# A change to a kernel

A Trainium2 kernel in raw Bass. Each change is traced through the code before it is run; then its result is given, and at the end why.

## The inputs

From the reference program:

~~~python
D_MODEL = 2048
BATCH = 1
SEQ = 512
DEPTH = 1
DEC_BATCH = 8
DEC_SEQ = 4
PAST_LEN = 2048
PAGE_SIZE = 128
MIX_WIDTH = D_MODEL
GLA_HEADS = 4
GLA_DV = (MIX_WIDTH // 2) // GLA_HEADS
GLA_DK = GLA_DV // 2
GLA_GATE_RANK = 16
GLA_TAU = 16.0
GLA_CHUNK = 64
GLA_QK_W = GLA_HEADS * GLA_DK
GLA_V_W = GLA_HEADS * GLA_DV
SWA_HEADS = 8
SWA_HD = (MIX_WIDTH // 2) // SWA_HEADS
SWA_W = SWA_HEADS * SWA_HD
SWA_PATTERNS = ((128, 1), (512, 4), (2048, 16))
SWA_MAX_WINDOW = 2048
D_FF = 5632
CONV_W = 3
EPS = 1e-6
IN_SIZES = (GLA_QK_W, GLA_QK_W, GLA_V_W, GLA_V_W, GLA_GATE_RANK, SWA_W, SWA_W, SWA_W)
IN_COLS = sum(IN_SIZES)
kernel_name = "hybrid_gla_dilated_swa_convffn_step"
F32 = jnp.float32
_drawn_inputs = setup_inputs
def setup_inputs(seed: int = 0) -> dict:
    key = jax.random.key(seed)
    ks = jax.random.split(key, 20)
    w_past = min(SWA_MAX_WINDOW, PAST_LEN)
    nrm = lambda k, shape: jax.random.normal(k, shape, F32)
    return {
        "x_prompt": nrm(ks[0], (BATCH, SEQ, D_MODEL)),
        "x_sample": nrm(ks[1], (DEC_BATCH, DEC_SEQ, D_MODEL)),
        "state_gla": nrm(ks[2], (DEPTH, DEC_BATCH, GLA_HEADS, GLA_DK, GLA_DV)),
        "cache_swa_k": nrm(ks[3], (DEPTH, DEC_BATCH, w_past, SWA_HEADS, SWA_HD)),
        "cache_swa_v": nrm(ks[4], (DEPTH, DEC_BATCH, w_past, SWA_HEADS, SWA_HD)),
        "state_ffn_conv": nrm(ks[5], (DEPTH, DEC_BATCH, CONV_W - 1, 2 * D_FF)),
        "g_attn_norm": 1.0 + 0.02 * nrm(ks[6], (DEPTH, D_MODEL)),
        "w_in": nrm(ks[7], (DEPTH, D_MODEL, IN_COLS)) * D_MODEL ** -0.5,
        "w_gate_up": nrm(ks[8], (DEPTH, GLA_GATE_RANK, GLA_QK_W)) * GLA_GATE_RANK ** -0.5,
        "b_gate": 0.1 * nrm(ks[9], (DEPTH, GLA_QK_W)),
        "g_gla_norm": 1.0 + 0.02 * nrm(ks[10], (DEPTH, GLA_V_W)),
        "w_out": nrm(ks[11], (DEPTH, MIX_WIDTH, D_MODEL)) * MIX_WIDTH ** -0.5,
        "g_ffn_norm": 1.0 + 0.02 * nrm(ks[12], (DEPTH, D_MODEL)),
        "w_up": nrm(ks[13], (DEPTH, D_MODEL, 2 * D_FF)) * D_MODEL ** -0.5,
        "w_conv": nrm(ks[14], (DEPTH, CONV_W, 2 * D_FF)) * CONV_W ** -0.5,
        "b_conv": 0.02 * nrm(ks[15], (DEPTH, 2 * D_FF)),
        "w_down": nrm(ks[16], (DEPTH, D_FF, D_MODEL)) * D_FF ** -0.5,
        "g_final": 1.0 + 0.02 * nrm(ks[17], (D_MODEL,)),
    }
def setup_inputs(seed=0):
    import zlib
    import numpy as np
    out = dict(_drawn_inputs(seed))
    spreads = {}
    factors = {'g_gla_norm': 6.993, 'g_ffn_norm': 2.938, 'b_conv': 4.219, 'g_final': 2.822}
    for name, (base, spread) in spreads.items():
        noise = np.random.default_rng([zlib.crc32(name.encode()), seed]).standard_normal(out[name].shape)
        drawn = base * np.exp(spread * noise) if base else spread * noise
        out[name] = __import__('jax').numpy.asarray(drawn.astype(out[name].dtype))
    for name, factor in factors.items():
        out[name] = (out[name] * factor).astype(out[name].dtype)
    return out
~~~

## The kernel

This version passes the check below. Parts that the changes do not touch are left out, as marked.

~~~python
import math
import concourse.bass as bass
import numpy as np
from concourse import mybir
F32 = mybir.dt.float32
F32R = mybir.dt.float32r
ACT = mybir.ActivationFunctionType
ALU = mybir.AluOpType
P = 128
D = 2048
KT = D // P
SEQ, NB, NQ = 512, 8, 4
SAMP = NB * NQ
T = SEQ + SAMP
HALF = T // 2
HEADS, HD = 8, 128
GH, DK, DV = 4, 128, 256
CH = 64
NCH = SEQ // CH
RANK = 16
TAU = 16.0
DFF = 5632
FT = DFF // P
GT = 4
NG = FT // GT
PAST = 2048
EPS = 1e-6
SCALE = float(HD) ** -0.5
UNIT = 2048
C_QA, C_KA, C_VA, C_GA, C_ZA = 0, 512, 1024, 2048, 3072
C_QB = C_ZA + RANK
C_KB, C_VB = C_QB + 1024, C_QB + 2048
IN_COLS = C_VB + 1024
U_GLA = 3 * HEADS
U_OUT = U_GLA + 6 * GH
U_FFN = U_OUT + KT
PAIR = 2 * GT
DOWN = 4
NEAR = 512
FAR = (PAST - NEAR) // 16
NKEY = NEAR + 4 * FAR + SAMP
NEG = -1.0e30
CHUNK_ROWS = 146
COPIES = (PAST - NQ) // CHUNK_ROWS
def at(c, it=None, k=0):
    return c if it is None else it * k + c
class Order:
    def __init__(self, eng, sem):
        self.eng, self.sem, self.base, self.n = eng, sem, 0, 0
    def mark(self, ins):
        ins.then_inc(self.sem, 1)
        self.n += 1
    def wait(self):
        self.eng.wait_ge(self.sem, self.base + self.n)
    def enter(self, it, per):
        self.start = self.base + self.n
        self.base, self.n, self.per = it * per + self.start, 0, per
    def leave(self, times):
        assert self.n == self.per, (self.n, self.per)
        self.base, self.n = self.start + times * self.per, 0
def build(nc, A, O):
    base = (nc.sbuf_base + 31) // 32 * 32
    end = 229344
    def place(name, shape, dt, off):
        n = int(np.prod(shape[1:])) * 4
        assert base + off + n <= end, (name, base + off + n - end)
        return nc.alloc_sbuf_tensor_at(name, shape, dt, offset=base + off), off + (n + 31) // 32 * 32
# ... lines 68 to 71 left out
    HB, o = place("residual", [P, KT * T], F32, o)
    RAW, WH, WL = [None, None], [None, None], [None, None]
# ... lines 74 to 77 left out
    o_za = o
    ZA, o = place("gate_rank", [RANK, T], F32, o)
    ACC, _ = place("square_sum", [P, T], F32, o_za)
    RN, o = place("inv_rms", [P, T], F32, o)
# ... lines 82 to 85 left out
    GZ, o = place("g_final", [P, KT], F32, o)
    GG, o = place("g_gla", [P, 2 * GH], F32, o)
    BG, o = place("b_gate", [P, GH], F32, o)
    SM, o = place("stats", [P, 24], F32, o)
    o_scr = o
# ... lines 91 to 94 left out
    SP_, o = place("probs", [P, 1280], F32, o)
    o_pt = o
    PT, o = place("probs_t", [P, 4, SEQ], F32, o)
    TABP, o = place("bias_prompt", [P, SEQ], F32, o)
    TABS, o = place("bias_sample", [SAMP, NKEY], F32, o)
    o_kt = o
    KTH, o = place("k_t_high", [P, NKEY - SAMP], F32R, o)
    KTL, o = place("k_t_low", [P, NKEY - SAMP], F32R, o)
    SS, o = place("probs_sample", [SAMP, NKEY], F32, o)
    PTS, o = place("probs_sample_t", [P, 9, SAMP], F32, o)
    QP, o = place("q_padded", [P, NB * (2 * SAMP + NQ)], F32R, o)
    OT, o = place("mixed_rows", [P, 2, P], F32, o)
    KR, VR = [None, None], [None] * 4
    VR[2], r = place("v_cache_rows2", [P, 8, HD], F32, o_pt)
    VR[3], r = place("v_cache_rows3", [P, 8, HD], F32, r)
    assert r - o_pt <= 4 * SEQ * 4
    r = o_hb
    for s in range(2):
        KR[s], r = place(f"k_rows{s}", [P, 8, HD], F32, r)
        VR[s], r = place(f"v_cache_rows{s}", [P, 8, HD], F32, r)
    assert r - o_hb <= 8 * T * 4
    o = o_kt
    ZRAW, o = place("za_raw", [P, KT, RANK], F32, o)
    ZZ, o = place("za_parts", [P, KT, 2 * SAMP], F32R, o)
    o = o_att
    QD, o = place("q_decayed", [P, T], F32, o)
    KD, o = place("k_decayed", [P, T], F32, o)
    EA, o = place("tmp_a", [P, T], F32, o)
    EB, o = place("tmp_b", [P, T], F32, o)
    o_la = o
    KN, o = place("k_to_end_rows", [P, 5, DK], F32, o)
    LA, _ = place("log_decay", [P, T], F32, o_la)
    GVN, o = place("gla_v_rows", [P, 5, DV], F32, o)
    ST, o = place("states", [P, NCH, DV], F32, o)
    S0, o = place("states_sample", [P, NB, DV], F32, o)
    VM, o = place("v_masked", [SAMP, 4, DV], F32, o)
    RESET, o = place("chunk_starts", [P, T], F32, o)
    PM, o = place("causal_pair", [P, P], F32, o)
    SMK, o = place("causal_sample", [SAMP, SAMP], F32, o)
    RM, o = place("row_of_sample", [SAMP, NB], F32, o)
    WG, o = place("w_gate", [RANK, DK], F32, o)
    ET, o = place("decay_total", [P, 16], F32, o)
    AT = KD
    o = o_scr
    AH, AL = [None, None], [None, None]
    for s in range(2):
        AH[s], o = place(f"act_high{s}", [P, GT, T], F32R, o)
        AL[s], o = place(f"act_low{s}", [P, GT, T], F32R, o)
    UW = 2 + SEQ + NB * 6
    CW = UW - 2
    UA, o = place("u_gate", [P, UW], F32, o)
    UV, o = place("u_value", [P, UW], F32, o)
    o_c = o
    CA, o = place("conv_gate", [P, CW], F32, o)
    CV, o = place("conv_value", [P, CW], F32, o)
    XR = [None, None]
    XR[0], o2 = place("x_again0", [P, T], F32, o_c)
    XR[1], o2 = place("x_again1", [P, T], F32, o2)
    assert o2 <= o
    SQ, o = place("squares", [P, T], F32, o)
    PR = SQ
    WC, o = place("w_conv", [P, 3, 2 * FT], F32, o)
    BC, o = place("b_conv", [P, 2 * FT], F32, o)
    CI = [None, None]
    CI[0], o = place("conv_in0", [P, 2, GT, 16], F32, o)
    CI[1], o = place("conv_in1", [P, 2, GT, 16], F32, o)
    CO = [None, None]
    CO[0], o = place("conv_out0", [P, 2, GT, 18], F32, o)
    CO[1], o = place("conv_out1", [P, 2, GT, 18], F32, o)
    bank = [nc.alloc_psum_tensor(n, [P, 512], F32) for n in ("bSA", "bSB", "bO", "bZ", "bT0", "bT1", "bPA", "bPB")]
    SA, SB, BO, BZ, T0, T1, PA, PB = bank
    PJ = [PA, PB]
    def sem(name):
        return nc.alloc_semaphore(name)
    raw_ready = [sem("raw_ready0"), sem("raw_ready1")]
    x_in, ga_in, consts_in, za_in = [sem(f"x_in{i}") for i in range(4)], sem("ga_in"), sem("consts_in"), sem("za_in")
    hi_done, lo_done = sem("hi_done"), sem("lo_done")
    xh_done, xl_done, sq_done = sem("xh_done"), sem("xl_done"), sem("sq_done")
    zs_done = sem("zs_done")
    sums_done, ms_done, sqrt_done, rn_done = sem("sums_done"), sem("ms_done"), sem("sqrt_done"), sem("rn_done")
    za_half, za_done = sem("za_half"), sem("za_done")
    half_done, half_read = sem("half_done"), sem("half_read")
# ... lines 177 to 188 left out
    qp_zero = sem("qp_zero")
    scratch_free, gconst_in, wg_in, s0_in = sem("scratch_free"), sem("gconst_in"), sem("wg_in"), sem("s0_in")
    z_done, z_read, e_done = sem("z_done"), sem("z_read"), sem("e_done")
    qd_done, kd_done, ke_done, dt_done, la_done = sem("qd_done"), sem("kd_done"), sem("ke_done"), sem("dt_done"), sem("la_done")
    gv_turned, gv_done = sem("gv_turned"), sem("gv_done")
    at_done, at_read, kn_turned, kn_done = sem("at_done"), sem("at_read"), sem("kn_turned"), sem("kn_done")
    inc_done, state_done, o_done, sqg_done = sem("inc_done"), sem("state_done"), sem("o_done"), sem("sqg_done")
    vm_done, us_done, ss_done = sem("vm_done"), sem("us_done"), sem("ss_done")
    sq2_done, gsum_done, gms_done, gsqrt_done = sem("sq2_done"), sem("gsum_done"), sem("gms_done"), sem("gsqrt_done")
    silu_done, mix_done, state_stored, sstate_stored = sem("silu_done"), sem("mix_done"), sem("state_stored"), sem("sstate_stored")
    mh_done, ml_done, xr_in = sem("mh_done"), sem("ml_done"), [sem("xr_in0"), sem("xr_in1")]
    hsq_done, acc_done = sem("hsq_done"), sem("acc_done")
# ... lines 201 to 205 left out
    y_done, out_stored, copied = sem("y_done"), sem("out_stored"), sem("copied")
    passed = sem("passed")
    act_own, dve_own, pool_own = sem("act_own"), sem("dve_own"), sem("pool_own")
    def w_cols(w, col):
        return w.rearrange("(k p) n -> p k n", p=P)[:, :, bass.ds(col, P) if not isinstance(col, int) else slice(col, col + P)]
    def raw3(s):
        return RAW[s][:, :].rearrange("p (k n) -> p k n", k=KT)
    def raw4(s):
        return RAW[s][:, :].rearrange("p (k n) -> p k n", k=GT)
    def hb(tile, lo=0, n=T):
        start = tile * T + lo
        return HB[:, start:start + n] if isinstance(tile, int) else HB[:, bass.ds(start, n)]
    def samples(ap):
        return ap.rearrange("p (b i) -> p b i", i=NQ)
    def addition(ch):
        j = (ch // 2) % 2
        return [T0, T1, BO, BZ][2 * (ch % 2) + ch // 4][:, j * DV:(j + 1) * DV]
    SQUARED = (0, 0, 2, 5, 7)
    MIX_ORDER, READY = [*range(8, KT), *range(8)], KT - 2
    POFF = [0, 128, 384, 768]
# ... lines 226 to 228 left out
    def _(sp):
        def load_unit(src, dst, c, it=None, k=0):
            if c >= 2:
                sp.wait_ge(lo_done, at(c - 1, it, k))
            sp.dma_start(dst(c % 2), src).then_inc(raw_ready[c % 2], 16)
        def copy_cache(kv, b, j):
            name = "cache_swa_k" if kv == 0 else "cache_swa_v"
            oname = "k_sample" if kv == 0 else "v_sample"
            n = CHUNK_ROWS * HEADS * HD
            row = HEADS * HD
            def flat(ap, first):
                v = ap.rearrange("b r h d -> b (r h d)")
                v = v[b:b + 1] if isinstance(b, int) else v[bass.ds(b, 1)]
                lo = first * row
                return v[:, lo:lo + n].rearrange("b (s m) -> (b s) m", s=16)
            sp.dma_start(flat(O[oname], j * CHUNK_ROWS), flat(A[name], NQ + j * CHUNK_ROWS)).then_inc(copied, 16)
        def head_of(ap, b, r0, n, h, pat, **kw):
            v = ap[b, r0:r0 + n]
            v = v[:, h:h + 1, :] if isinstance(h, int) else v[:, bass.ds(h, 1), :]
            return v.rearrange(pat, **kw)
        def load_near(name, dst, b, h, s):
            near = head_of(A[name], b, PAST - NEAR, NEAR, h, "(p j) h d -> p j (h d)", j=4)
            sp.dma_start(dst[:, 0:4, :], near).then_inc(s, 16)
        def load_far(name, dst, b, h, s):
            far = head_of(A[name], b, 0, PAST - NEAR, h, "(a r) h d -> a r (h d)", r=16)[:, 0:4, :]
            sp.dma_start(dst[0:FAR, 4:8, :], far).then_inc(s, 16)
        sp.dma_start(GA[:, :], A["g_attn"]).then_inc(ga_in, 16)
        sp.dma_start(ZRAW[:, :, :], A["w_in"].rearrange("(k p) n -> p k n", p=P)[:, :, C_ZA:C_ZA + RANK]).then_inc(za_in, 16)
        for i in range(4):
            sp.dma_start(HB[:, :].rearrange("p (k t) -> p k t", k=KT)[:, 4 * i:4 * i + 4, :],
                         A["x_t"][:, 4 * i:4 * i + 4, :]).then_inc(x_in[i], 16)
        w_in = A["w_in"]
        for c, col in enumerate((C_QB, C_KB, C_VB, C_QB + P, C_KB + P, C_VB + P)):
            load_unit(w_cols(w_in, col), raw3, c)
            if c == 1:
                for dst, name in ((ONES, "ones"), (IDENT, "ident"), (GF, "g_ffn"), (GZ, "g_final"), (GG, "g_gla"), (BG, "b_gate")):
                    sp.dma_start(dst[:, :], A[name]).then_inc(consts_in, 16)
        sp.wait_ge(sums_done, 2)
        def swa_loads(h, hc, it, cols):
            def k_rows(b):
                n = 8 * hc + b - 1
                if n > 0:
                    sp.wait_ge(k_turned, at(n, it, 16))
                load_near("cache_swa_k", KR[b % 2], b, h, k_in[b % 2])
                load_far("cache_swa_k", KR[b % 2], b, h, k_in[b % 2])
            def v_rows(b):
                n = 16 * hc + 2 * (b - 4)
                if b in (2, 3):
                    sp.wait_ge(pv_done, at(hc + 1, it, 2))
                for i, load in enumerate((load_near, load_far)):
                    if n >= 0 and b not in (2, 3):
                        sp.wait_ge(pvs_done, at(n + i + 1, it, 32))
                    load("cache_swa_v", VR[b % 4], b, h, [vnear_in, vfar_in][i][b % 4])
# ... lines 282 to 292 left out
            for b in range(5, NB):
                k_rows(b)
            for b in range(4, NB):
                v_rows(b)
            load_unit(w_cols(w_in, cols[2]), raw3, u + 2, it, 6)
        def next_cols(h):
            return [h * P + (c + 2 * P) for c in (C_QB, C_KB, C_VB)]
# ... lines 300 to 306 left out
        swa_loads(7, 7, None, [C_VA + P, C_GA, C_GA + P])
        with sp.Fori(0, GH - 1) as it:
            cols = [it * P + (C_QA + P), it * P + (C_KA + P), it * DV + (C_VA + DV),
                    it * DV + (C_VA + DV + P), it * DV + (C_GA + DV), it * DV + (C_GA + DV + P)]
            j = 0
            for i, col in enumerate(cols):
                load_unit(w_cols(w_in, col), raw3, U_GLA + 6 + i, it, 6)
                for _ in range(3 if i < 2 else 2):
                    copy_cache(1, it, j)
                    j += 1
            assert j == COPIES
        w_out = A["w_out"]
        for m in range(3):
            load_unit(w_cols(w_out, m * P), raw3, U_OUT + m)
        def load_x(m, mc, it=None):
            if mc >= 2:
                sp.wait_ge(half_read, at(2 * (U_OUT + mc - 2) + 2, it, 8))
            sp.dma_start(XR[mc % 2][:, :], A["x_t"][:, bass.ds(m, 1), :].rearrange("p o t -> p (o t)")
                         if it is not None else A["x_t"][:, m, :]).then_inc(xr_in[mc % 2], 16)
        sp.wait_ge(mix_done, 2 * GH)
        sp.wait_ge(state_stored, 16 * GH)
        sp.wait_ge(sstate_stored, 16 * GH)
        sp.dma_start(WC[:, :, :], A["w_conv"]).then_inc(conv_in, 16)
        sp.dma_start(BC[:, :], A["b_conv"]).then_inc(conv_in, 16)
        load_x(0, 0)
        load_x(1, 1)
        with sp.Fori(0, 3) as it:
            for i in range(4):
                load_unit(w_cols(w_out, it * 4 * P + (3 + i) * P), raw3, U_OUT + 3 + i, it, 4)
                load_x(it * 4 + (2 + i), 2 + i, it)
                for j in range([0, 4, 8, 11][i], [4, 8, 11, 14][i]):
                    copy_cache(0, it, j)
        load_unit(w_cols(w_out, 15 * P), raw3, U_OUT + 15)
        load_x(14, 14)
        load_x(15, 15)
        w_up, w_down = A["w_up"], A["w_down"].rearrange("(n k p) m -> n p k m", k=GT, p=P)
        cin = A["conv_in"].rearrange("p (s n) x -> p s n x", s=2)
        def up_units(g, c, it=None, k=0, after=None):
            for j in range(GT):
                for s in range(2):
                    col = (s * FT + j) * P
                    col = g * (GT * P) + col
                    load_unit(w_cols(w_up, col), raw3, c + 2 * j + s, it, k)
                    if after:
                        after(2 * j + s)
        def down_units(g, c, it=None, k=0, after=None):
            for m in range(DOWN):
                src = w_down[g] if isinstance(g, int) else w_down[bass.ds(g, 1)].rearrange("o p k m -> (o p) k m")
                load_unit(src[:, :, m * 512:(m + 1) * 512], raw4, c + m, it, k)
                if after:
                    after(PAIR + m)
# ... lines 358 to 362 left out
                def after(k, p=p):
                    n = p * (PAIR + DOWN) + k
                    if n < COPIES:
                        copy_cache(0, it + 3, n)
                    if n >= 2 * (PAIR + DOWN) - COPIES:
                        copy_cache(1, it + 3, n - (2 * (PAIR + DOWN) - COPIES))
                g = it * 2 + (1 + p)
                sp.wait_ge(conv_done, it * (2 * PAIR) + (PAIR if p else 1))
                sp.dma_start(CI[(1 + p) % 2][:, :, :, :], cin[:, :, bass.ds(g * GT, GT), :]).then_inc(ci_in[(1 + p) % 2], 16)
                up_units(g, c, it, 2 * (PAIR + DOWN), after)
                down_units(it * 2 + p, c + PAIR, it, 2 * (PAIR + DOWN), after)
        down_units(NG - 1, U_FFN + NG * PAIR + (NG - 1) * DOWN)
        for i in range(4):
            sp.wait_ge(y_done, 4 * i + 4)
            sp.dma_start(O["y_t"][:, 4 * i:4 * i + 4, :],
                         HB[:, 4 * i * T:(4 * i + 4) * T].rearrange("p (k t) -> p k t", k=4)).then_inc(out_stored, 16)
        sp.wait_ge(out_stored, 16 * 4)
        sp.wait_ge(copied, 16 * 2 * NB * COPIES)
    @block.tensor
    def _(pe):
        def mm3(out, w_h, w_l, x_h, x_l, first, last):
            pe.matmul(out, w_h, x_h, start=first, stop=False)
            pe.matmul(out, w_h, x_l, start=False, stop=False)
            return pe.matmul(out, w_l, x_h, start=False, stop=last)
        def sums(src, banks=PJ):
            for x in range(2):
                ins = pe.matmul(banks[x][:, 0:HALF], ONES[:, :], src[:, x * HALF:(x + 1) * HALF], start=True, stop=True)
                ins.then_inc(sums_done, 1)
        def steps(x, c, lo, hi, it=None, k=0):
            if lo == 0 and x == 0:
                pe.wait_ge(lo_done, at(c + 1, it, k))
            if lo == 0 and c >= 1:
                pe.wait_ge(half_read, at(2 * c + x - 1, it, 2 * k))
            s = c % 2
            for kt in range(lo, hi):
                w = slice(kt * P, (kt + 1) * P)
                t = slice(x * HALF, (x + 1) * HALF)
                ins = mm3(PJ[x][:, 0:HALF], WH[s][:, w], WL[s][:, w], XH[:, kt, t], XL[:, kt, t], kt == 0, kt == KT - 1)
            if hi == KT:
                ins.then_inc(half_done, 1)
        def project(x, c, it=None, k=0):
            steps(x, c, 0, KT, it, k)
        def both_halves(banks, c, order, x_h, x_l, ready, lo, hi, done):
            s = c % 2
            for n in range(lo, hi):
                pe.wait_ge(ready, n + 1)
                w = slice(order[n] * P, (order[n] + 1) * P)
                for x in range(2):
                    t = slice(x * HALF, (x + 1) * HALF)
                    ins = mm3(banks[x][:, 0:HALF], WH[s][:, w], WL[s][:, w], x_h[:, order[n], t], x_l[:, order[n], t], n == 0, n == KT - 1)
                    if n == KT - 1:
                        ins.then_inc(done, 1)
        def first_out(lo, hi):
            both_halves(PJ, U_OUT, MIX_ORDER, XH, XL, ml_done, lo, hi, half_done)
        def part(u, lo, hi, it, k):
            while lo < hi:
                x, n = (lo // KT) % 2, lo % KT
                end = min(KT, n + hi - lo)
                steps(x, u + lo // (2 * KT), n, end, it, k)
                lo += end - n
        def turn(out, in_, n):
            return pe.transpose(out, in_, IDENT[0:n, 0:n])
# ... lines 425 to 442 left out
            def n(per, c):
                return at(per * hc + c, it, 2 * per)
# ... lines 445 to 465 left out
            def turn_keys(b):
                pe.wait_ge(k_in[b % 2], at(32 * (4 * hc + b // 2 + 1), it, 32 * 8))
                for j in range(4):
                    turn(T0[:, j * P:(j + 1) * P], KR[b % 2][:, j, :], P)
                for j in range(4):
                    ins = turn(T1[:, j * FAR:(j + 1) * FAR], KR[b % 2][0:FAR, 4 + j, :], FAR)
                ins.then_inc(k_turned, 1)
# ... lines 473 to 523 left out
        def gla_head(it, c, last):
            def n(per, d):
                return at(per * c + d, it, per)
            u = U_GLA + 3 + 6 * c
            g0, g1 = GRP[:, 0], GRP[:, 1]
            pe.wait_ge(wg_in, n(16, 16))
            pe.wait_ge(za_done, 2)
            pe.wait_ge(half_read, at(2 * u, it, 12))
            pe.matmul(T0[:, 0:SEQ], WG[:, :], ZA[:, 0:SEQ], start=True, stop=True)
            pe.matmul(T1[:, 0:SAMP], WG[:, :], ZA[:, SEQ:T], start=True, stop=True).then_inc(z_done, 1)
            project(0, u, it, 6)
            project(1, u, it, 6)
            def turn_v(src):
                for j in range(4):
                    turn(BO[:, j * P:(j + 1) * P], src[:, j * P:(j + 1) * P], P)
                turn(T1[0:SAMP, 0:P], src[:, SEQ:T], P).then_inc(gv_turned, 1)
# ... lines 540 to 579 left out
            for w in range(2):
                dv = slice(w * P, (w + 1) * P)
                o_ = T0[:, w * SAMP:(w + 1) * SAMP]
                pe.matmul(o_, GVN[0:SAMP, 4, dv], AT[0:SAMP, SEQ:T], start=w == 0, stop=True, skip_group_check=True)
                for b in range(NB):
                    cols = slice(b * NQ, (b + 1) * NQ)
                    ins = pe.matmul(o_[:, cols], S0[:, b, dv], QD[:, SEQ + b * NQ:SEQ + (b + 1) * NQ], start=False, stop=True, skip_group_check=True)
            ins.then_inc(o_done, 1)
            if not last:
                project(1, u + 3, it, 6)
            else:
                pe.wait_ge(lo_done, U_OUT + 1)
                pe.wait_ge(half_read, 2 * U_OUT)
                first_out(0, 7)
            def sample_adds(i):
                pe.wait_ge(vm_done, n(2, i + 1))
                for b in range(4):
                    dst = [T1, BO][b // 2]
                    ins = pe.matmul(dst[:, (b % 2) * DV:(b % 2 + 1) * DV], KN[0:SAMP, 4, :], VM[:, b, :], start=True, stop=True)
                ins.then_inc(us_done, 1)
            sample_adds(0)
            pe.wait_ge(sq2_done, n(1, 1))
            pe.matmul(BZ[:, 0:SEQ], ONES[:, :], EA[:, 0:SEQ], start=True, stop=True)
            pe.wait_ge(ss_done, n(2, 1))
            pe.matmul(T1[:, 0:SAMP], ONES[:, :], EA[:, SEQ:T], start=True, stop=True).then_inc(gsum_done, 1)
            if not last:
                project(0, u + 4, it, 6)
            else:
                first_out(7, READY)
            pe.wait_ge(gms_done, n(2, 2))
            sample_adds(1)
            if not last:
                project(1, u + 4, it, 6)
                project(0, u + 5, it, 6)
                project(1, u + 5, it, 6)
        with pe.Fori(0, GH - 1) as it:
            gla_head(it, 0, False)
        gla_head(None, GH - 1, True)
        first_out(READY, KT)
        project(0, U_OUT + 1)
        project(1, U_OUT + 1)
# ... lines 621 to 671 left out
    def _(act):
        own = Order(act, act_own)
        def hi(c, it=None, k=0, ffn=None):
            act.wait_ge(raw_ready[c % 2], at(16 * (c // 2 + 1), it, 8 * k))
            if ffn is not None:
                act.wait_ge(fhalf_done, at(ffn, it, 96))
            elif c >= 2:
                act.wait_ge(half_done, at(2 * c - 2, it, 2 * k))
            act.activation(WH[c % 2][:, :], RAW[c % 2][:, :], ACT.Copy).then_inc(hi_done, 1)
        def square(lo_, hi_):
            for k in range(lo_, hi_):
                act.wait_ge(xl_done, k + 1)
                act.activation(hb(k), hb(k), ACT.Square).then_inc(sq_done, 1)
        act.wait_ge(za_in, 16)
        act.wait_ge(qp_zero, 2)
        act.activation(ZZ[:, :, 0:RANK], ZRAW[:, :, :], ACT.Copy).then_inc(zs_done, 1)
        act.wait_ge(ga_in, 16)
        for i in range(4):
# ... lines 690 to 701 left out
            def n(per, c):
                return at(per * hc + c, it, 2 * per)
# ... lines 704 to 731 left out
        act.wait_ge(scratch_free, 1)
        act.wait_ge(gconst_in, 16 * 4)
        def mixed_high(lo, hi):
            act.wait_ge(half_done, 2 * U_OUT)
            act.wait_ge(mix_done, hi - 8)
            for k in MIX_ORDER[lo:hi]:
                act.activation(XH[:, k, :], hb(k), ACT.Copy).then_inc(mh_done, 1)
        def gla_head(it, c, last):
            def n(per, d):
                return at(per * c + d, it, per)
            u = U_GLA + 3 + 6 * c
            g = GRP[:, 1]
            act.wait_ge(z_done, n(1, 1))
            bg = BG[:, c:c + 1] if it is None else BG[:, bass.ds(it, 1)]
            act.activation(LA[:, 0:SEQ], T0[:, 0:SEQ], ACT.Identity, bias=bg).then_inc(z_read, 1)
            act.activation(LA[:, SEQ:T], T1[:, 0:SAMP], ACT.Identity, bias=bg).then_inc(z_read, 1)
            act.wait_ge(z_read, n(2, 2))
            own.mark(act.activation(EA[:, :], LA[:, :], ACT.Abs))
            own.wait()
            own.mark(act.activation(EB[:, :], EA[:, :], ACT.Exp, scale=-1.0))
            own.wait()
            act.activation(EA[:, :], EB[:, :], ACT.Ln, bias=1.0).then_inc(e_done, 1)
            hi(u + 1, it, 6)
            act.wait_ge(la_done, n(1, 1))
            act.activation(EB[:, :], LA[:, :], ACT.Exp, scale=1.0 / TAU).then_inc(e_done, 1)
            act.activation(EA[:, :], LA[:, :], ACT.Exp, scale=-1.0 / TAU).then_inc(e_done, 1)
            own.mark(act.activation(ET[:, 0:NCH], LA[:, 0:SEQ].rearrange("p (c t) -> p c t", t=CH)[:, :, CH - 1], ACT.Exp, scale=1.0 / TAU))
            act.activation(ET[:, 8:16], samples(LA[:, SEQ:T])[:, :, NQ - 1], ACT.Exp, scale=1.0 / TAU).then_inc(e_done, 1)
            act.wait_ge(dt_done, n(2, 2))
            act.activation(EB[:, :], EB[:, :], ACT.Exp, scale=1.0 / TAU).then_inc(e_done, 1)
            def v_rows(w):
                act.wait_ge(gv_turned, n(2, w + 1))
                dv = slice(w * P, (w + 1) * P)
                act.activation(GVN[:, 0:4, dv], BO[:, :].rearrange("p (j d) -> p j d", j=4), ACT.Copy).then_inc(gv_done, 1)
                act.activation(GVN[0:SAMP, 4, dv], T1[0:SAMP, 0:P], ACT.Copy).then_inc(gv_done, 1)
            v_rows(0)
            hi(u + 2, it, 6)
            act.wait_ge(kn_turned, n(1, 1))
            act.activation(KN[:, 0:4, :], T0[:, :].rearrange("p (j d) -> p j d", j=4), ACT.Copy).then_inc(kn_done, 1)
            act.activation(KN[0:SAMP, 4, :], T1[0:SAMP, 0:P], ACT.Copy).then_inc(kn_done, 1)
            v_rows(1)
            hi(u + 3, it, 6)
            act.wait_ge(half_read, at(2 * u + 6, it, 12))
            for w in range(2):
                act.activation(g[:, 1 + w, :], g[:, 1 + w, :], ACT.Silu).then_inc(silu_done, 1)
            if last:
                mixed_high(0, READY)
            hi(u + 4, it, 6)
            act.wait_ge(o_done, n(1, 1))
            act.activation(EA[:, 0:SEQ], SA[:, 0:SEQ], ACT.Square).then_inc(sqg_done, 1)
            act.activation(EA[:, SEQ:T], T0[:, 0:SAMP], ACT.Square).then_inc(sqg_done, 1)
            act.activation(EB[:, 0:SEQ], SB[:, 0:SEQ], ACT.Square).then_inc(sqg_done, 1)
            act.activation(EB[:, SEQ:T], T0[:, SAMP:2 * SAMP], ACT.Square).then_inc(sqg_done, 1)
            if not last:
                hi(u + 5, it, 6)
            act.wait_ge(gms_done, n(2, 2))
            act.activation(EB[:, :], EB[:, :], ACT.Sqrt).then_inc(gsqrt_done, 1)
            if not last:
                hi(u + 6, it, 6)
        with act.Fori(0, GH - 1) as it:
            own.enter(it, 3)
            gla_head(it, 0, False)
            own.leave(GH - 1)
        gla_head(None, GH - 1, True)
        act.wait_ge(mix_done, 2 * GH)
        mixed_high(READY, KT)
        def out_step(c, it=None, k=0):
            m = c - U_OUT
            if m:
                hi(c + 1, it, k)
            act.wait_ge(half_read, at(2 * c + 2, it, 2 * k))
            if m:
                act.wait_ge(acc_done, at(m + 1, it, k))
            act.activation(SQ[:, :], hb(m if it is None else it * k + m), ACT.Square).then_inc(hsq_done, 1)
        out_step(U_OUT)
        out_step(U_OUT + 1)
        with act.Fori(0, 7) as it:
            for i in range(2):
                out_step(U_OUT + 2 + i, it, 2)
        for k in range(KT):
            act.activation(XH[:, k, :], hb(k), ACT.Copy, scale=GF[:, k:k + 1]).then_inc(fh_done, 1)
        def used(c):
            if c < PAIR:
                return 2 * (c + 1)
            r, i = divmod(c - PAIR, PAIR + DOWN)
            return 16 + 48 * r + (2 * (i + 1) if i < PAIR else 16 + 8 * (i - PAIR + 1))
        def next_hi(c, it=None):
            i = c - U_FFN
            if i == 0:
                act.wait_ge(raw_ready[(c + 1) % 2], 16 * ((c + 1) // 2 + 1))
                act.wait_ge(half_done, 2 * U_FFN)
                act.activation(WH[(c + 1) % 2][:, :], RAW[(c + 1) % 2][:, :], ACT.Copy).then_inc(hi_done, 1)
            else:
                hi(c + 1, it, 24, ffn=used(i - 1))
        def up_post(g, gc, j, s, f, it=None):
            t = 2 * (GT * gc + j) + s
            act.wait_ge(fhalf_read, at(f + 2, it, 96))
            U, C = (UA, CA) if s == 0 else (UV, CV)
# ... lines 830 to 871 left out
    def _(dve):
        own = Order(dve, dve_own)
        def lo(c, it=None, k=0):
            dve.wait_ge(hi_done, at(c + 1, it, k))
            dve.tensor_tensor(WL[c % 2][:, :], RAW[c % 2][:, :], WH[c % 2][:, :].bitcast(F32), ALU.subtract).then_inc(lo_done, 1)
        def mean_inv(rn_n, banks=PJ):
            dve.wait_ge(sums_done, 2 * rn_n)
            for x in range(2):
                dve.tensor_scalar(RN[:, x * HALF:(x + 1) * HALF], banks[x][:, 0:HALF], 1.0 / D, EPS, ALU.mult, ALU.add).then_inc(ms_done, 1)
            dve.wait_ge(sqrt_done, rn_n)
            dve.reciprocal(RN[:, :], RN[:, :]).then_inc(rn_done, 1)
            dve.wait_ge(rn_done, rn_n)
        def read_half(dst, x, scale, c, it=None, k=0):
            dve.wait_ge(half_done, at(2 * c + x + 1, it, 2 * k))
            t = slice(x * HALF, (x + 1) * HALF)
            dve.scalar_tensor_tensor(dst[:, t], PJ[x][:, 0:HALF], scale, RN[:, t], ALU.mult, ALU.mult).then_inc(half_read, 1)
        def add_squares(lo_, hi_):
            for k in range(max(lo_, 1), hi_):
                dve.wait_ge(sq_done, k + 1)
                if k > 1:
                    own.wait()
                ins = dve.tensor_tensor(ACC[:, :], hb(0) if k == 1 else ACC[:, :], hb(k), ALU.add)
                if k == KT - 1:
                    ins.then_inc(acc_done, 1)
                else:
                    own.mark(ins)
        dve.wait_ge(zs_done, 1)
        dve.tensor_tensor(ZZ[:, :, SAMP:SAMP + RANK], ZRAW[:, :, :], ZZ[:, :, 0:RANK].bitcast(F32), ALU.subtract).then_inc(zs_done, 1)
        dve.wait_ge(ga_in, 16)
        for i in range(4):
# ... lines 902 to 910 left out
        for x in range(2):
# ... lines 912 to 915 left out
            own.wait()
            dve.tensor_tensor(ZA[:, t], ZA[:, t], RN[0:RANK, t], ALU.mult).then_inc(za_done, 1)
        for u in range(3):
            read_half(GRP[:, 0, u], 0, SCALE if u == 0 else 1.0, u)
# ... lines 920 to 923 left out
            def n(per, c):
                return at(per * hc + c, it, 2 * per)
# ... lines 926 to 998 left out
        dve.wait_ge(scratch_free, 1)
        dve.wait_ge(gconst_in, 16 * 4)
        def mixed_low(lo, hi):
            for i in range(lo, hi):
                k = MIX_ORDER[i]
                dve.wait_ge(mh_done, i + 1)
                dve.tensor_tensor(XL[:, k, :], hb(k), XH[:, k, :].bitcast(F32), ALU.subtract).then_inc(ml_done, 1)
        def gla_head(it, c, last):
            def n(per, d):
                return at(per * c + d, it, per)
# ... lines 1009 to 1013 left out
            own.wait()
            dve.tensor_tensor_scan(LA[:, :], RESET[:, :], LA[:, :], 0.0, ALU.mult, ALU.add).then_inc(la_done, 1)
            read_half(g1[:, 0], 0, 1.0, u, it, 6)
            dve.wait_ge(e_done, n(5, 2))
# ... lines 1018 to 1020 left out
            def left(ap, width):
                v = ap.rearrange("p (c t) -> p c t", t=width)
                return v, v[:, :, width - 1:width]
            v, tot = left(LA[:, 0:SEQ], CH)
            dve.tensor_tensor(EB[:, 0:SEQ].rearrange("p (c t) -> p c t", t=CH), tot.broadcast_to([P, NCH, CH]), v, ALU.subtract).then_inc(dt_done, 1)
            v, tot = left(LA[:, SEQ:T], NQ)
            dve.tensor_tensor(samples(EB[:, SEQ:T]), tot.broadcast_to([P, NB, NQ]), v, ALU.subtract).then_inc(dt_done, 1)
            dve.tensor_tensor(KD[:, :], g0[:, 1], EA[:, :], ALU.mult).then_inc(kd_done, 1)
            read_half(g1[:, 0], 1, 1.0, u, it, 6)
# ... lines 1030 to 1033 left out
            dve.tensor_tensor(AT[:, 0:SEQ].rearrange("p (j t) -> p j t", t=P), SA[:, :].rearrange("p (j t) -> p j t", t=P),
                              PM[:, :].unsqueeze(1).broadcast_to([P, 4, P]), ALU.mult).then_inc(at_read, 1)
            dve.tensor_tensor(AT[0:SAMP, SEQ:T], SB[0:SAMP, 0:SAMP], SMK[:, :], ALU.mult).then_inc(at_read, 1)
            lo(u + 2, it, 6)
            read_half(g1[:, 1], 0, 1.0, u + 1, it, 6)
            def masked(i):
                for b in range(4):
                    ins = dve.tensor_scalar(VM[:, b, :], GVN[0:SAMP, 4, :], RM[:, 4 * i + b:4 * i + b + 1], None, ALU.mult)
                ins.then_inc(vm_done, 1)
# ... lines 1043 to 1049 left out
            for ch in range(NCH):
# ... lines 1051 to 1053 left out
                else:
                    dve.wait_ge(state_done, n(8, ch))
                    dve.scalar_tensor_tensor(ST[:, ch, :], ST[:, ch - 1, :], ET[:, ch:ch + 1], add, ALU.mult, ALU.add).then_inc(state_done, 1)
            read_half(g1[:, 2], 1, 1.0, u + 2, it, 6)
            if not last:
# ... lines 1059 to 1066 left out
            def sample_states(i):
                dve.wait_ge(us_done, n(2, i + 1))
                for b in range(4):
                    add = [T1, BO][b // 2][:, (b % 2) * DV:(b % 2 + 1) * DV]
                    s = S0[:, 4 * i + b, :]
                    ins = dve.scalar_tensor_tensor(s, s, ET[:, 8 + 4 * i + b:9 + 4 * i + b], add, ALU.mult, ALU.add)
                ins.then_inc(ss_done, 1)
            sample_states(0)
            dve.wait_ge(gsum_done, n(1, 1))
# ... lines 1076 to 1106 left out
        def out_step(c, it=None, k=0):
            m = c - U_OUT
            if m:
                lo(c + 1, it, k)
            for x in range(2):
                if x == 0:
                    dve.wait_ge(xr_in[m % 2], at(16 * (m // 2 + 1), it, 8 * k))
                    if m == 0:
                        dve.wait_ge(mh_done, KT)
                dve.wait_ge(half_done, at(2 * c + x + 1, it, 2 * k))
                dst = hb(m if it is None else it * k + m, x * HALF, HALF)
                t = slice(x * HALF, (x + 1) * HALF)
                dve.tensor_tensor(dst, PJ[x][:, 0:HALF], XR[m % 2][:, t], ALU.add).then_inc(half_read, 1)
        out_step(U_OUT)
        out_step(U_OUT + 1)
# ... lines 1122 to 1127 left out
        def up_post(gc, c, j, s, f, it=None, g=None):
            t = 2 * (GT * gc + j) + s
            U, C = (UA, CA) if s == 0 else (UV, CV)
# ... lines 1131 to 1168 left out
        def down_post(c, f, m4, nxt, it=None):
            if nxt:
                lo(c + 1, it, 24)
            for j in range(4):
                for x in range(2):
                    n = f + 2 * j + x
                    dve.wait_ge(fhalf_done, at(n + 1, it, 96))
                    d = hb(4 * m4 + j, x * HALF, HALF)
                    dve.tensor_tensor(d, d, bank[n % 8][:, 0:HALF], ALU.add).then_inc(fhalf_read, 1)
# ... lines 1178 to 1192 left out
        mean_inv(3)
        for k in range(KT):
            dve.scalar_tensor_tensor(hb(k), hb(k), GZ[:, k:k + 1], RN[:, :], ALU.mult, ALU.mult).then_inc(y_done, 1)
    @block.gpsimd
    def _(pool):
        def alone():
            pool.sem_inc(passed, 1)
        pool.memset(QP[:, :].bitcast(F32), 0.0).then_inc(qp_zero, 1)
        pool.memset(ZZ[:, :, :].bitcast(F32), 0.0).then_inc(qp_zero, 1)
        pool.wait_ge(qp_zero, 2)
        pool.dma_start(TABP[:, :], A["tab_prompt"][0]).then_inc(tabp_in, 16)
        pool.dma_start(TABS[:, :], A["tab_sample"][0]).then_inc(tabs_in, 16)
        pool.sem_inc(rows_free, 1)
        pool.sem_inc(state_free, 1)
        pool.sem_inc(pvs_read, 1)
        def swa_head(hc, it):
            def n(per, c):
                return at(per * hc + c, it, 2 * per)
            g = GRP[:, hc % 2]
            h = hc if it is None else it * 2 + hc
            pool.wait_ge(half_read, n(6, 2))
            alone()
            qp = QP[:, :].rearrange("p (b x) -> p b x", x=2 * SAMP + NQ)
            pool.tensor_copy(qp[:, :, 0:NQ], samples(g[:, 0, SEQ:T])).then_inc(qp_high, 1)
            pool.wait_ge(qp_high, n(1, 1))
# ... lines 1218 to 1220 left out
            def rows(name):
                v = O[name][:, PAST - NQ:PAST]
                return v[:, :, bass.ds(h, 1), :].rearrange("b i h d -> b i (h d)")
# ... lines 1224 to 1231 left out
            pool.wait_ge(smax_done, n(1, 1))
            alone()
            pool.dma_start(TABS[:, :], A["tab_sample"][bass.ds(h + 1, 1)].rearrange("h p t -> (h p) t")).then_inc(tabs_in, 16)
            pool.wait_ge(head_stored, n(64, 64))
            pool.sem_inc(rows_free, 1)
        with pool.Fori(0, HEADS // 2) as it:
            for hh in range(2):
                swa_head(hh, it)
        pool.wait_ge(head_stored, 64 * HEADS)
        pool.wait_ge(tabp_in, 16 * (HEADS + 1))
        pool.wait_ge(tabs_in, 16 * (HEADS + 1))
        pool.wait_ge(pvs_read, HEADS + 1)
        pool.dma_start(RESET[:, :], A["reset"]).then_inc(gconst_in, 16)
        pool.dma_start(PM[:, :], A["pair_mask"]).then_inc(gconst_in, 16)
        pool.dma_start(SMK[:, :], A["sample_mask"]).then_inc(gconst_in, 16)
        pool.dma_start(RM[:, :], A["row_mask"]).then_inc(gconst_in, 16)
        pool.sem_inc(scratch_free, 1)
        pool.dma_start(WG[:, :], A["w_gate"][:, 0:DK]).then_inc(wg_in, 16)
        def gla_head(it, c):
            def n(per, d):
                return at(per * c + d, it, per)
            h = c if it is None else it
            src = A["state_gla"][:, bass.ds(h, 1)] if it is not None else A["state_gla"][:, h:h + 1]
            pool.dma_start(S0[:, :, :], src.rearrange("b h p v -> (h p) b v")).then_inc(s0_in, 16)
            if it is not None:
                pool.wait_ge(z_done, n(1, 1))
                alone()
                pool.dma_start(WG[:, :], A["w_gate"][:, bass.ds(h * DK + DK, DK)]).then_inc(wg_in, 16)
            pool.wait_ge(state_done, n(8, 8))
            alone()
            dst = O["state_prompt"][bass.ds(h, 1)] if it is not None else O["state_prompt"][h:h + 1]
            pool.dma_start(dst.rearrange("h p v -> (h p) v"), ST[:, NCH - 1, :]).then_inc(state_stored, 16)
            pool.wait_ge(ss_done, n(2, 2))
            alone()
            dst = O["state_sample"][:, bass.ds(h, 1)] if it is not None else O["state_sample"][:, h:h + 1]
            pool.dma_start(dst.rearrange("b h p v -> (h p) b v"), S0[:, :, :]).then_inc(sstate_stored, 16)
            pool.wait_ge(state_stored, n(16, 16))
            pool.wait_ge(sstate_stored, n(16, 16))
            pool.sem_inc(state_free, 1)
        with pool.Fori(0, GH - 1) as it:
            gla_head(it, 0)
        gla_head(None, GH - 1)
        def add_squares(c, it=None, k=0, first=False):
            pool.wait_ge(hsq_done, at(c + 1, it, k))
            alone()
            if first:
                if c:
                    pool.wait_ge(sums_done, 4)
                pool.tensor_copy(ACC[:, :], SQ[:, :]).then_inc(acc_done, 1)
            else:
                pool.wait_ge(acc_done, at(c + 1, it, k))
                alone()
                pool.tensor_tensor(ACC[:, :], ACC[:, :], SQ[:, :], ALU.add).then_inc(acc_done, 1)
        pool.wait_ge(mix_done, 2 * GH)
        add_squares(0, first=True)
        with pool.Fori(0, KT - 1) as it:
            add_squares(1, it, 1)
        cout = O["conv_out"].rearrange("p (s n) x -> p s n x", s=2)
        def keep_rows(g, gc, f, it=None):
# ... lines 1291 to 1293 left out
            for j in range(GT):
                for s in range(2):
                    t = 2 * (GT * gc + j) + s
                    U = UA if s == 0 else UV
# ... lines 1298 to 1317 left out
        pool.wait_ge(head_stored, 64 * HEADS)
        pool.wait_ge(state_stored, 16 * GH)
        pool.wait_ge(sstate_stored, 16 * GH)
    block.__exit__(None, None, None)
def _multiplicity(d):
    return sum(((d >= 0) & (d <= w) & (d % s == 0)).astype(np.int64) for w, s in ((128, 1), (512, 4), (2048, 16)))
def _bias(d, ok=True):
    c = np.where(ok, _multiplicity(d), 0)
    out = []
    for h in range(HEADS):
        slope = 2.0 ** (-8.0 * (h + 1) / HEADS)
        out.append(np.where(c > 0, -slope * d + np.log(np.maximum(c, 1)), NEG))
    out.append(out[-1])
    return np.stack(out).astype(np.float32)
# ... lines 1332 to 1354 left out
_OUTS = {
# ... lines 1356 to 1359 left out
def kernel(**inputs):
    import concourse.bacc as _bacc
    from concourse.bass_utils import run_bass_kernel_spmd as _run
    def tiles(v):
        v = np.asarray(v)
        return v.reshape(*v.shape[:-1], -1, P)
# ... lines 1366 to 1385 left out
    A = {k: nc.dram_tensor(f"in_{k}", v.shape, mybir.dt.from_np(v.dtype), kind="ExternalInput").ap() for k, v in arrays.items()}
    O = {k: nc.dram_tensor(f"out_{k}", s, F32, kind="ExternalOutput").ap() for k, s in _OUTS.items()}
# ... lines 1388 to 1398 left out
~~~

## The check

Each version is built for the chip and then run in the instruction-level simulator with its race detector on. The run must end, and the outputs must be finite and agree with the reference within bounds. A version can fail by a data race, a semaphore race, a deadlock, NaN or inf, wrong values, a read of memory that it has not written, or a refusal by the build. The simulator fills memory that was never written with NaN and refuses most reads of bytes that still belong to an earlier tile.

## Change 1, to the kernel above

~~~diff
--- before.py
+++ after.py
@@ -104,6 +104,11 @@
     PTS, o = place("probs_sample_t", [P, 9, SAMP], F32, o)
     QP, o = place("q_padded", [P, NB * (2 * SAMP + NQ)], F32R, o)
     OT, o = place("mixed_rows", [P, 2, P], F32, o)
+    o_reset = o
+    RESET, o = place("chunk_starts", [P, T], F32, o)
+    PM, o = place("causal_pair", [P, P], F32, o)
+    SMK, o = place("causal_sample", [SAMP, SAMP], F32, o)
+    RM, o = place("row_of_sample", [SAMP, NB], F32, o)
     KR, VR = [None, None], [None] * 4
     VR[2], r = place("v_cache_rows2", [P, 8, HD], F32, o_pt)
     VR[3], r = place("v_cache_rows3", [P, 8, HD], F32, r)
@@ -112,6 +117,7 @@
     for s in range(2):
         KR[s], r = place(f"k_rows{s}", [P, 8, HD], F32, r)
         VR[s], r = place(f"v_cache_rows{s}", [P, 8, HD], F32, r)
+    WG, r = place("w_gate", [RANK, DK], F32, r)
     assert r - o_hb <= 8 * T * 4
     o = o_kt
     ZRAW, o = place("za_raw", [P, KT, RANK], F32, o)
@@ -127,13 +133,9 @@
     GVN, o = place("gla_v_rows", [P, 5, DV], F32, o)
     ST, o = place("states", [P, NCH, DV], F32, o)
     S0, o = place("states_sample", [P, NB, DV], F32, o)
+    ET, o = place("decay_total", [P, 16], F32, o)
     VM, o = place("v_masked", [SAMP, 4, DV], F32, o)
-    RESET, o = place("chunk_starts", [P, T], F32, o)
-    PM, o = place("causal_pair", [P, P], F32, o)
-    SMK, o = place("causal_sample", [SAMP, SAMP], F32, o)
-    RM, o = place("row_of_sample", [SAMP, NB], F32, o)
-    WG, o = place("w_gate", [RANK, DK], F32, o)
-    ET, o = place("decay_total", [P, 16], F32, o)
+    assert o <= o_reset
     AT = KD
     o = o_scr
     AH, AL = [None, None], [None, None]
@@ -144,13 +146,11 @@
     CW = UW - 2
     UA, o = place("u_gate", [P, UW], F32, o)
     UV, o = place("u_value", [P, UW], F32, o)
-    o_c = o
     CA, o = place("conv_gate", [P, CW], F32, o)
     CV, o = place("conv_value", [P, CW], F32, o)
     XR = [None, None]
-    XR[0], o2 = place("x_again0", [P, T], F32, o_c)
-    XR[1], o2 = place("x_again1", [P, T], F32, o2)
-    assert o2 <= o
+    XR[0], _ = place("x_again0", [P, T], F32, o_reset)
+    XR[1], _ = place("x_again1", [P, T], F32, o_la)
     SQ, o = place("squares", [P, T], F32, o)
     PR = SQ
     WC, o = place("w_conv", [P, 3, 2 * FT], F32, o)
@@ -161,6 +161,7 @@
     CO = [None, None]
     CO[0], o = place("conv_out0", [P, 2, GT, 18], F32, o)
     CO[1], o = place("conv_out1", [P, 2, GT, 18], F32, o)
+    assert o <= o_reset
     bank = [nc.alloc_psum_tensor(n, [P, 512], F32) for n in ("bSA", "bSB", "bO", "bZ", "bT0", "bT1", "bPA", "bPB")]
     SA, SB, BO, BZ, T0, T1, PA, PB = bank
     PJ = [PA, PB]
@@ -323,13 +324,15 @@
                 sp.wait_ge(half_read, at(2 * (U_OUT + mc - 2) + 2, it, 8))
             sp.dma_start(XR[mc % 2][:, :], A["x_t"][:, bass.ds(m, 1), :].rearrange("p o t -> p (o t)")
                          if it is not None else A["x_t"][:, m, :]).then_inc(xr_in[mc % 2], 16)
+        sp.wait_ge(la_done, GH)
+        load_x(0, 0)
+        sp.wait_ge(ss_done, 2 * GH)
+        load_x(1, 1)
         sp.wait_ge(mix_done, 2 * GH)
         sp.wait_ge(state_stored, 16 * GH)
         sp.wait_ge(sstate_stored, 16 * GH)
         sp.dma_start(WC[:, :, :], A["w_conv"]).then_inc(conv_in, 16)
         sp.dma_start(BC[:, :], A["b_conv"]).then_inc(conv_in, 16)
-        load_x(0, 0)
-        load_x(1, 1)
         with sp.Fori(0, 3) as it:
             for i in range(4):
                 load_unit(w_cols(w_out, it * 4 * P + (3 + i) * P), raw3, U_OUT + 3 + i, it, 4)
@@ -372,11 +375,10 @@
                 up_units(g, c, it, 2 * (PAIR + DOWN), after)
                 down_units(it * 2 + p, c + PAIR, it, 2 * (PAIR + DOWN), after)
         down_units(NG - 1, U_FFN + NG * PAIR + (NG - 1) * DOWN)
-        for i in range(4):
-            sp.wait_ge(y_done, 4 * i + 4)
-            sp.dma_start(O["y_t"][:, 4 * i:4 * i + 4, :],
-                         HB[:, 4 * i * T:(4 * i + 4) * T].rearrange("p (k t) -> p k t", k=4)).then_inc(out_stored, 16)
-        sp.wait_ge(out_stored, 16 * 4)
+        for k in range(0, KT, 2):
+            sp.wait_ge(y_done, k + 2)
+            sp.dma_start(O["y_t"][:, k:k + 2, :], HB[:, k * T:(k + 2) * T].rearrange("p (k t) -> p k t", k=2)).then_inc(out_stored, 16)
+        sp.wait_ge(out_stored, 16 * (KT // 2))
         sp.wait_ge(copied, 16 * 2 * NB * COPIES)
     @block.tensor
     def _(pe):
@@ -590,7 +592,7 @@
             else:
                 pe.wait_ge(lo_done, U_OUT + 1)
                 pe.wait_ge(half_read, 2 * U_OUT)
-                first_out(0, 7)
+                first_out(0, 4)
             def sample_adds(i):
                 pe.wait_ge(vm_done, n(2, i + 1))
                 for b in range(4):
@@ -605,7 +607,7 @@
             if not last:
                 project(0, u + 4, it, 6)
             else:
-                first_out(7, READY)
+                first_out(4, READY)
             pe.wait_ge(gms_done, n(2, 2))
             sample_adds(1)
             if not last:
@@ -1202,6 +1204,12 @@
         pool.wait_ge(qp_zero, 2)
         pool.dma_start(TABP[:, :], A["tab_prompt"][0]).then_inc(tabp_in, 16)
         pool.dma_start(TABS[:, :], A["tab_sample"][0]).then_inc(tabs_in, 16)
+        pool.dma_start(RESET[:, :], A["reset"]).then_inc(gconst_in, 16)
+        pool.dma_start(PM[:, :], A["pair_mask"]).then_inc(gconst_in, 16)
+        pool.dma_start(SMK[:, :], A["sample_mask"]).then_inc(gconst_in, 16)
+        pool.dma_start(RM[:, :], A["row_mask"]).then_inc(gconst_in, 16)
+        pool.wait_ge(sums_done, 2)
+        pool.dma_start(WG[:, :], A["w_gate"][:, 0:DK]).then_inc(wg_in, 16)
         pool.sem_inc(rows_free, 1)
         pool.sem_inc(state_free, 1)
         pool.sem_inc(pvs_read, 1)
@@ -1241,12 +1249,7 @@
         pool.wait_ge(tabp_in, 16 * (HEADS + 1))
         pool.wait_ge(tabs_in, 16 * (HEADS + 1))
         pool.wait_ge(pvs_read, HEADS + 1)
-        pool.dma_start(RESET[:, :], A["reset"]).then_inc(gconst_in, 16)
-        pool.dma_start(PM[:, :], A["pair_mask"]).then_inc(gconst_in, 16)
-        pool.dma_start(SMK[:, :], A["sample_mask"]).then_inc(gconst_in, 16)
-        pool.dma_start(RM[:, :], A["row_mask"]).then_inc(gconst_in, 16)
         pool.sem_inc(scratch_free, 1)
-        pool.dma_start(WG[:, :], A["w_gate"][:, 0:DK]).then_inc(wg_in, 16)
         def gla_head(it, c):
             def n(per, d):
                 return at(per * c + d, it, per)
~~~

### Trace

1. The hunks, in order.
- Layout: RESET, PM, SMK, RM move behind OT, starting at `o_reset`.
- WG moves into the HB alias behind KR/VR.
- GLA scratch loses those five tiles; ET now precedes VM; `assert o <= o_reset`.
- XR[0] sits at `o_reset` (on RESET), XR[1] at `o_la` (on KN and LA).
- A second `assert o <= o_reset` follows CO.
- SP: `load_x(0, 0)` behind `la_done >= GH`, `load_x(1, 1)` behind `ss_done >= 2*GH`, both ahead of the `mix_done` wait.
- Output: 8 stores of 2 tiles; `y_done`, `out_stored`.
- PE: `first_out` split at 4 in place of 7.
- Pool: four mask loads (`gconst_in`) and the first WG load (`wg_in`, behind `sums_done >= 2`) move to the start; the late copies go.

2. Space. Each [P, T] tile is 544 × 4 = 2176 bytes. The attention chain grows by RESET 2176 + PM 512 + SMK 128 + RM 32 = 2848. NKEY = 512 + 384 + 32 = 928. From SP_ to OT: 5120 + 8192 + 2048 + 3712 + 3584 + 3584 + 3712 + 1152 + 2176 + 1024 = 34304, plus whatever lines 91 to 94 place. Those lines and 68 to 85 are partly left out, so the total against `end` cannot be formed.
GLA chain from `o_att`: 4 × 2176 = 8704; KN 2560; GVN 5120; ST 8192; S0 8192; ET 64; VM 4096; total 36928. That exceeds 34304 by 2624, so the first assert needs at least 2624 bytes between `o_att` and SP_. GVN names a separate tile for GLA values, and the attention tiles of lines 91 to 94 are not printed; the assert stays undecided here.
FFN chain from `o_scr`: AH/AL 4 × 8704 = 34816; UW = 562, UA/UV 2 × 2272; CA/CV 2 × 2240; SQ 2176; WC 1056; BC 352; CI 2 × 512; CO 2 × 576; total 49600. `o_reset` is `o_scr` + 34304 + the unprinted tiles, so they must supply 15296. GRP is indexed as [P, 2, 3, T], 13056 bytes, leaving 2240 for the rest. Plausible with one row tile, not provable.

3. WG inside HB. KR and VR take 4 × 4096 = 16384; WG adds 512, giving 16896 ≤ 8 × 2176 = 17408. WG lies in bytes 16384..16896, inside hb(7), which spans 15232..17408, taking `o_hb` as the start of HB. Does the first load collide with x? hb(7) is written by the x load, squared by ACT, and read in DVE `add_squares`, whose last add increments `acc_done`. The sums read ACC and increment `sums_done`. SP guards the KR/VR loads into the same HB range with `sp.wait_ge(sums_done, 2)`, and Pool now has `pool.wait_ge(sums_done, 2)` directly ahead of the WG load. The link from `acc_done` to the sums is left out, but ACC is only complete once all sixteen tiles were added, so that wait covers the readers of hb(7).

4. Is hb(7) overwritten while WG lives? `MIX_ORDER` is 8..15 then 0..7, and `mixed_high` waits `mix_done >= hi - 8`: 6 for READY = 14, which covers tiles 8..15 and 0..5. So `mix_done` counts GLA tiles 0..7, two per head; attention fills 8..15. Head c writes tiles 2c and 2c+1, so tile 7 is written only at the end of head 3. WG loads: first at the start, then for head h+1 after `z_done >= h+1` (h = 0, 1, 2). Head 3: PE waits `wg_in >= 64`, reads WG, increments `z_done` on the T1 matmul. The mix write depends on `gsqrt_done`, from `gms_done`, `gsum_done`, later PE matmuls of that head. The Trainium skill, "TensorE: Matmul & The Clock Gate", states matmuls finish in program order, so both WG reads precede it. The mix write lines themselves are left out. The reload for head 1 still waits on `z_done >= 1`, behind `wg_in >= 16`, so one DMA at a time is on `wg_in`.

5. Masks at the start. Four DMAs on `gconst_in`; ACT and DVE wait `16 * 4` = 64, the full count, so no partial total is waited on. The bytes behind OT belong to no attention tile; ZRAW/ZZ start at `o_kt` and take 1024 + 4096, inside KTH/KTL (7168). The removed block held no waits; `scratch_free` keeps its four waits. Previously the GLA `S0` load followed the same waits and still does.

6. XR[0] on RESET. The printed reader is `tensor_tensor_scan(LA, RESET, LA, ...).then_inc(la_done, 1)`, once per head: values 1, 2, 3, 4. `sp.wait_ge(la_done, GH)` = 4 is the completion of the last scan. XR[0] is 2176 bytes, exactly RESET, so PM, SMK, RM stay intact for head 3. The scan followed `gconst_in >= 64`, which orders the mask write before this one.

7. XR[1] on KN/LA, bytes `o_la`..+2176. Head 3 accesses: ACT and DVE use LA, then ACT writes KN (`kn_done`), PE reads KN in the state additions and in `sample_adds(0)`, `sample_adds(1)`. `ss_done` rises once per `sample_states(i)`, twice per head (Pool waits `n(2, 2)`), so 8 means `sample_states(1)` of head 3 finished, which waited `us_done >= 8`, the last matmul of `sample_adds(1)`. That is the last KN reader printed; earlier PE readers finish first by matmul order. LA readers precede the KN writes into the same bytes, and `sample_adds` consumes KN. KN[0:SAMP, 4] spans 2048..2560 and partly overlaps XR[1]; it is covered by the same count.

8. XR lifetime. Later loads wait `half_read >= 2*(U_OUT+mc-2)+2`, unchanged. Does XR[1] overlap FFN tiles live during the output projection? `o_la` = `o_att` + 8704. SQ starts at `o_scr` + 43840, WC and BC after it; for overlap `o_att` would sit over 32000 past `o_scr`, while step 2 puts it near GRP's end. XR[1] then lies in AH/AL, first written in the FFN, after the last XR read feeding `half_read`. ST and S0 start 7680 and more beyond `o_la`, so the state stores in flight are untouched.

9. Deadlock on SP? The new waits follow `load_unit` for U_OUT..U_OUT+2, as the `mix_done` wait did. `la_done = 4` and `ss_done = 8` come from head 3, which needs no further SP work. No cycle appears.

10. `first_out(0, 4)` waits `ml_done` 1..4, then (4, 14) waits 5..14 later in PE order. Waits only move later; `start` at n = 0 and `stop` at n = 15 are unchanged. T1 and BZ groups sit in other banks than PA, PB.

11. Output: k = 0 waits `y_done >= 2`, k = 14 waits 16; DVE increments once per tile. Eight DMAs give 128 = `16 * (KT // 2)`.

12. Forecast. No printed access is unordered. The open points are the two asserts and the 2848-byte growth, which depend on unprinted tiles. The riskiest new access is `load_x(1, 1)` over KN, closed by `sp.wait_ge(ss_done, 2 * GH)`. A pass is expected, with a build refusal next most likely.

Verdict before the run: it passes the check (chance of passing: 77 in 100).

### Result

The version failed with a data race.

~~~text
RaceCondition: Single-core race (core 0)
WRITE(squares_116) without proper synchronization with prior op READ(states_sample_103) that updates sstate_stored to 64, but this WRITE only waited on sstate_stored >= 48. The prior op is SDMA packets on SWDGE queue 0 (qPoolDynamic) engines 0,1,2,3,4,5,6,7,8,9,10,11,12,13,14,15 (#69 on engine 0).
Prior Instruction I-12217 :  PL DMACopy out=[dt.float32@out_state_sample_set+98304:[[256, 128], [131072, 8], [1, 256]]] in=[dt.float32@states_sample_103_set:[[2048, 128], [256, 8], [1, 256]]] queue=qPoolDynamic mode=Copy oob_is_err=True cce_op=AluOpType.bypass single_packet=False ant_dge_precooked=False  update:S[sstate_stored]+=16
Current Instruction I-9146 : ACT Activation wait:S[half_read]>=98 out=[dt.float32@squares_116_set:[[544, 128], [1, 544]]] in=[dt.float32@residual_51_set:[[8704, 128], [1, 544]], 0, 1, 0] func=ActivationFunctionType.Square  update:S[hsq_done]++1
~~~

## Trying a fix

The prior READ is Pool's head-3 store of S0, the fourth raise of `sstate_stored`, to 64. The current WRITE is ACT's `Square` into SQ: `half_read >= 98` is 2 * 48 + 2, so it is `out_step(U_OUT)`. SQ shares bytes with S0, and ACT's known order reaches only 48. Formerly SP waited `state_stored` and `sstate_stored` for 64 before `load_x(0, 0)`; `xr_in`, DVE's add and `half_read` carried that order to ACT. Moving `load_x(0, 0)` ahead of those waits cut the chain. ACT needs both totals before its first square. A wait there keeps the early loads. Later squares wait `acc_done >= m + 1`, which Pool raises only after its own waits on both stores; the WC and BC loads remain behind SP's waits.

~~~diff
--- before.py
+++ after.py
@@ -806,4 +806,6 @@
                 act.wait_ge(acc_done, at(m + 1, it, k))
             act.activation(SQ[:, :], hb(m if it is None else it * k + m), ACT.Square).then_inc(hsq_done, 1)
+        act.wait_ge(state_stored, 16 * GH)
+        act.wait_ge(sstate_stored, 16 * GH)
         out_step(U_OUT)
         out_step(U_OUT + 1)
~~~

ACT's first write to SQ now follows all four stores of ST and all four of S0, each counted to its full 64. The stores depend on `state_done` and `ss_done` of head 3, which need no output-projection square, so no cycle arises. No space or count changes. The residual risk is a second race over the moved XR tiles or masks that this one hid; the printed waits order those accesses, so a pass is likely. Chance of passing: 86 in 100.

The patched version passed the check.

The run confirms that ACT's first square needed an order behind the stores of `S0`; the patched version was not run on a chip. The `sstate_stored` wait is a cure and keeps the early loads, though that square can no longer overlap the stores. "ACT needs both totals" is shown only for `sstate_stored`: no run left the `state_stored` wait out, and whether `SQ` also meets `ST` depends on `o_att`, which is left out.

## Why change 1 failed

The deciding rule: an engine's write must be ordered after the completion of an earlier DMA that reads those bytes, for example by a wait for its full count, its own or through other engines. The Trainium skill, "DMA: Bandwidth & Descriptors", agrees: only the full increment marks a DMA as finished. On a chip a late store could carry squares into `state_sample`; timing decides whether it does.

The trace in hindsight. Step 8 closed with "ST and S0 start 7680 and more beyond `o_la`, so the state stores in flight are untouched", which tests only XR[1]'s bytes. Step 9 examined the moved loads for deadlock alone. Step 1 named only `mix_done` of the three waits that the loads jumped over, and no step asked what inherited the other two. ACT's `out_step`, with `if m:` skipping its other waits at m = 0, was never visited.

The trace's own numbers indicated the overlap: `SQ` spans `o_scr` + 43840..46016 and `S0` spans `o_att` + 24576..32768. They meet when `o_att` − `o_scr` lies between 11072 and 21440; step 8's estimate near 13056 falls inside. The exact `o_att` is left out.

The sums of step 2 recount correctly. Step 12's "No printed access is unordered" is false: the printed Square into `SQ` is not ordered after the printed store of `S0`. Step 12 also named `load_x(1, 1)` as the riskiest access, while the race came from moving `load_x(0, 0)`.

To carry over. When an instruction is moved above a semaphore wait, follow its completion semaphore through every downstream engine, and check that any access reached that way which conflicts with the work that the skipped wait covered is still ordered after that work by another wait or chain of waits. Aliased scratch counts as the same bytes.
